# A change to a kernel

A Trainium2 kernel in raw Bass. Each change is traced through the code before it is run; then its result is given, and at the end why.

## The inputs

From the reference program:

~~~python
D_MODEL = 1024
BATCH = 1
SEQ = 512
DEPTH = 1
N_META = 16
EPS = 1e-6
D_FF = 2816
MLA_HEADS = 8
MLA_Q_RANK = 256
MLA_KV_RANK = 128
MLA_NOPE = 64
MLA_ROPE = 32
MLA_V = 64
ROPE_THETA = 10000.0
Q_BLOCK = 128
GDN_HEADS = 8
GDN_DK = 64
GDN_DV = 64
CONV_K = 4
CHUNK = 64
SPLITS = (MLA_Q_RANK, MLA_KV_RANK, MLA_ROPE,
          GDN_HEADS * GDN_DK, GDN_HEADS * GDN_DK, GDN_HEADS * GDN_DV,
          GDN_HEADS, GDN_HEADS, GDN_HEADS * GDN_DV,
          D_MODEL, D_MODEL)
D_IN = sum(SPLITS)
GDN_CONV_CH = 2 * GDN_HEADS * GDN_DK + GDN_HEADS * GDN_DV
HEAD_DIM = 64
D_MIX = D_MODEL
A_HEADS = D_MIX // 2 // HEAD_DIM
A_KV = A_HEADS // 4
B_HEADS = D_MIX // 2 // HEAD_DIM
B_KV = B_HEADS // 4
D_A = A_HEADS * HEAD_DIM
D_B = B_HEADS * HEAD_DIM
KV_A = A_KV * HEAD_DIM
KV_B = B_KV * HEAD_DIM
N_HEADS_TOTAL = A_HEADS + B_HEADS
SWA_WINDOW = 128
ATTN_BLOCK = 128
CMP_LEN = 32
CMP_STRIDE = 16
CMP_HIDDEN = 256
SEL_LEN = 64
SEL_TOPK = 16
NSA_WINDOW = 512
NSA_Q_CHUNK = 32
def setup_inputs(seed=0):
    out = dict(first_inputs(seed))
    for name, value in second_inputs(seed + 1).items():
        if name != "x":
            out[name + "_2"] = value
    return out
def setup_inputs(seed=0):
    import zlib
    import numpy as np
    out = dict(_drawn_inputs(seed))
    spreads = {}
    factors = {'ffn1_norm': 5.821,
     'mix_norm': 4.563,
     'q_norm': 8.0,
     'kv_norm': 8.0,
     'gdn_norm': 7.908,
     'ffn2_norm': 7.483,
     'final_norm': 2.902,
     'b_ada_2': 8.0,
     'norm_gain_2': 5.818,
     'b_nsa_gate_2': 8.0,
     'q_gain_a_2': 8.0,
     'k_gain_a_2': 8.0,
     'sinks_2': 49.783,
     'q_gain_b_2': 8.0,
     'k_gain_cmp_2': 8.0,
     'k_gain_sel_2': 8.0,
     'k_gain_win_2': 8.0,
     'cmp_pos_k_2': 8.0,
     'cmp_pos_v_2': 3.282,
     'w_cmp_k1_2': 5.766,
     'w_cmp_k2_2': 5.322,
     'rel_bias_2': 4.322}
    for name, (base, spread) in spreads.items():
        noise = np.random.default_rng([zlib.crc32(name.encode()), seed]).standard_normal(out[name].shape)
        drawn = base * np.exp(spread * noise) if base else spread * noise
        out[name] = __import__('jax').numpy.asarray(drawn.astype(out[name].dtype))
    for name, factor in factors.items():
        out[name] = (out[name] * factor).astype(out[name].dtype)
    return out
~~~

## The kernel

This version passes the check below. Parts that the changes do not touch are left out, as marked.

~~~python
import math
from contextlib import ExitStack
import numpy as np
import concourse.bass as bass
from concourse import mybir
P = 128
D_MODEL, SEQ, N_META, D_FF = 1024, 512, 16, 2816
EPS = 1e-6
KD = D_MODEL // P
T1 = N_META + SEQ
HT = T1 // 2
NH = 8
FJ = D_FF // P
FH = FJ // 2
QT = SEQ // P
CH = 64
# ... lines 17 to 51 left out
for _name, _c in [("ident", 128), ("ones", 128), ("bones", 128), ("cos", T1), ("sin", T1),
                  ("mA", 256), ("mB", 256), ("cneg", 4 * NCMP), ("c01", 4 * NCMP), ("i64", CH),
                  ("mlater", CH), ("hs", 4 * NH), ("hm", 64), ("lvl", LEVELS * CH), ("sel", 4 * 128),
# ... lines 55 to 59 left out
def build(nc, io):
# ... lines 61 to 66 left out
    def at(name, shape, dtype, off):
        return nc.alloc_sbuf_tensor_at(name, shape, dtype, offset=off)
# ... lines 69 to 73 left out
    def place(name, shape, dtype=f32):
# ... lines 75 to 77 left out
        return at(name, shape, dtype, off)
# ... lines 79 to 86 left out
    MOD = place("MOD", [P, 24])
    CST = place("CST", [P, 8])
# ... lines 89 to 91 left out
    NSINK = place("NSINK", [P, NH])
# ... lines 93 to 96 left out
    def region(start, *items):
        off, out = start, []
        for name, shape, dtype in items:
            out.append(at(name, shape, dtype, off))
# ... lines 101 to 107 left out
    RSTD, SQ, _ = region(a_u, ("RSTD", [P, T1], f32), ("SQ", [P, KD, T1], f32))
    _, _, GH, GL, TANH, SILU, GF, ADA, SILUC, JUNK, SILUT, _ = region(
# ... lines 110 to 113 left out
    GHS, GLS, _ = region(a_u + size([P, T1]) + size([P, 48]), ("GHS", [P, FH, SEQ], f32r), ("GLS", [P, FH, SEQ], f32r))
# ... lines 115 to 119 left out
    RQ, RK, _ = region(a_u + 8 * size([P, T1]) + size([P, 3, T1]), ("RQ", [P, T1], f32), ("RK", [P, T1], f32))
# ... lines 121 to 129 left out
    CHM, _ = region(a_qk, ("CHM", [P, 2, P], f32r))
# ... lines 131 to 134 left out
    GSQ, _ = region(a_tr - size([P, 8, T1]), ("GSQ", [P, 8, T1], f32))
    TR, a_prc = region(a_tr, ("TR", [40, 4, NROW], f32))
    EU, _ = region(a_tr, ("EU", U3, f32))
    PRC, GPB, _ = region(a_prc, ("PRC", [P, 12, NROW], f32), ("GPB", [P, NU], f32))
# ... lines 139 to 145 left out
    VTANH, _ = region(arena + 2 * size(U3), ("VTANH", [P, 4, T1], f32))
# ... lines 147 to 150 left out
    VN, _ = region(a_qk + 3 * size(U3), ("VN", [P, 2, 4, CH], f32))
    UL2, UH2, _ = region(a_prc + 12 * size([P, NROW]) - 2 * size([P, KD, SEQ]), ("UL2", [P, KD, SEQ], f32r),
                         ("UH2", [P, KD, SEQ], f32r))
    GOH, GOL, OSQ, OR, ZT, _ = region(
# ... lines 155 to 159 left out
    P2, VT, DT, OC, a_oc = region(
        a_v, ("P2", [P, 21, SEQ], f32), ("VT", [P, QT, TOKEN_COLS], f32),
        ("DT", [P, 16, 256], f32), ("OC", [P, QT, SEQ], f32))
    W1K, _ = region(a_v + 13 * size([P, SEQ]), ("W1K", [P, 16, 256], f32))
    W1V, _ = region(a_oc - size([P, QT, SEQ]) - size([P, 16, 256]), ("W1V", [P, 16, 256], f32))
    XP, _ = region(a_oc - size([P, QT, SEQ]), ("XP", [P, 2, 16, 64], f32))
    HTN, HCT, _ = region(a_oc, ("HTN", [P, 256], f32), ("HCT", [P, 256], f32))
    CPT, _ = region(a_oc, ("CPT", [NCMP, 2, NH, P], f32))
# ... lines 168 to 171 left out
    KSQ, KRS, _ = region(a_psq, ("KSQ", [P, 32], f32), ("KRS", [P, 32], f32))
    PSQ, PRS = (TAB[:, TABS[x]:TABS[x] + 2 * SEQ].rearrange("p (a b) -> p a b", a=2) for x in ("cos", "lvl"))
    CPB, _ = region(a_v, ("CPB", [P, 4 * NH, NCMP], f32))
    YH, YL, _ = region(arena, ("YH", [P, KD, SEQ], f32r), ("YL", [P, KD, SEQ], f32r))
    PB2, PTS2, NM2, RS2, RI2, NMF, YW, _ = region(
        a_oc, ("PB2", [P, 2, 2, SEQ], f32), ("PTS2", [P, 2, 2, SEQ], f32), ("NM2", [P, 12 * NH], f32),
        ("RS2", [P, 12 * NH], f32), ("RI2", [P, 12 * NH], f32), ("NMF", [P, 2, 16], f32),
        ("YW", [P, SEQ], f32))
    OB, YF, _ = region(a_v, ("OB", [P, SEQ], f32), ("YF", [P, SEQ], f32))
    DSB = KEEP[:, 0:SEQ]
    RIX = PSQ[:, 0, :]
    PS = ctx.enter_context(nc.psum_tensor("PS", [P, 8, 512], f32))
# ... lines 184 to 217 left out
    def load_h(eng, i):
        ks = slice(i * KD // 2, (i + 1) * KD // 2)
# ... lines 220 to 242 left out
    s_ps, max_rdy, exp_rdy = sem("scores_in_psum"), sem("max_ready"), sem("exp_ready")
# ... lines 244 to 284 left out
    U0, I0, G0 = 4 * NH, 4 * QT, QT
# ... lines 286 to 296 left out
    def stream(eng, name, body, straight=False, first=0):
        n0, count = START[name], COUNT[name]
        at_ = ORDER.index(name)
        after = chunk_width(ORDER[at_ + 1], 0) if at_ + 1 < len(ORDER) else 0
        head = 2 if n0 == 0 else first
# ... lines 302 to 309 left out
        if trips > 1:
# ... lines 311 to 315 left out
            done = head + 2 * trips
        else:
            done = head
        for j in range(done, count):
# ... lines 320 to 331 left out
    def runs(b):
        out, r = [], 0
        while r < UB:
            t, n = divmod(b * UB + r, NCH)
            m = min(UB - r, NCH - n)
            out.append((t, n, m, r))
            r += m
        return out
    R8, A8, B8 = slice(32, 32 + NH), slice(64, 64 + NH), slice(96, 96 + NH)
# ... lines 341 to 343 left out
    def pieces(w):
        return [(0, w, 0)] if w <= 512 else [(0, HT, 512 - HT), (HT, HT, 0)]
    def head_pairs():
        out = []
        for qi in range(QT):
            for b, kind in enumerate(("A", "sel", "win")):
                for j in range(4):
                    first = max(qi - 1, 0) if kind == "A" else 0
                    w = P * (qi + 1 - first)
                    out.append(dict(qi=qi, b=b, kind=kind, j=j, first=first, w=w, near=min(w, 2 * P),
# ... lines 354 to 359 stand in the diff
    def scored(i, p):
        return 2 * i + p + 1 if i < WIDE else WIDE + i + 1
    def scores(i, p, a, b):
        x = LATENT[i]
        if x["n"] > SEQ:
            return PS[:, 2 * p:2 * p + 2, :].rearrange("p a b -> p (a b)")[:, a:b]
        return PS[:, 2 * (i % 2) + p, a:b]
    block = ctx.enter_context(nc.Block())
    @block.sync
    def _(sp):
# ... lines 370 to 389 left out
        def spread_rows():
# ... lines 391 to 394 left out
            for i, (t, landed) in enumerate(((EU, kx_ld), (QX, qx_ld))):
# ... lines 396 to 399 left out
                                 bass.AP(io["rows"].tensor, (NH * i + p) * NROW, [[0, CH], [2 * NROW, 4], [1, NROW]]))\
# ... lines 401 to 416 left out
    def _(pool):
# ... lines 418 to 427 left out
        for h in (2, 6, 3, 7):
            rows = slice(32 * (h % 4), 32 * (h % 4) + 32)
# ... lines 430 to 465 left out
        pool.dma_start(DT[:, :, :], bass.AP(io["rev"].tensor, 127, [[383, P], [P * 384, 16], [1, 256]]))\
# ... lines 467 to 471 left out
        def gated(y, f, qi, ys):
            sl = slice(P * qi, P * (qi + 1))
            G2(tiles4(y[:, :]), tiles4(y[:, :]), P2[:, 13 + f:17 + f, sl], ALU.mult).then_inc(ot_f, 1)
            pool.wait_ge(ot_hi, G0 + ys)
            G2(YL[:, f:f + 4, sl], tiles4(y[:, :]), YH[:, f:f + 4, sl].bitcast(f32), ALU.subtract).then_inc(ot_lo, 1)
        for qi in range(QT):
# ... lines 478 to 489 left out
    def _(pe):
        mm = nc.tensor.matmul
        def mm3(out, slot, c, hi, lo, first, last, w=P):
            mm(out, WHI[:, slot, c:c + w], hi, start=first, stop=False)
            mm(out, WLO[:, slot, c:c + w], hi, start=False, stop=False)
            return mm(out, WHI[:, slot, c:c + w], lo, start=False, stop=last)
        def square_sums(v):
            c0, w = NORMS[v]
            if v in SUMMED:
                turn, wide = SUMMED[v]
                pe.wait_ge(acc_rdy, sum(1 + KD // SUMMED[x][1] for x in (1, 3, 4)[:turn + 1]))
                for b, (a, n, c) in enumerate(pieces(w)):
# ... lines 502 to 516 left out
        def ffn(f, c0, w):
            hi, lo = parts(3 * f)
            gh, gl = hidden(f)
            for half in range(2):
                def up(n, j, turn, slot, nxt):
# ... lines 522 to 527 left out
                    for k in range(KD):
# ... lines 529 to 533 left out
                        for which in range(2):
                            for b, (a, m, c) in enumerate(pieces(w)):
# ... lines 536 to 539 left out
                def down(n, j, turn, slot, nxt):
                    pe.wait_ge(lo_rdy, n + 2)
                    pe.wait_ge(evac, n - 1)
                    for k in range(FH):
                        pe.wait_ge(gl_rdy, (2 * f + half) * FH + k + 1)
                        for b, (a, m, c) in enumerate(pieces(w)):
# ... lines 546 to 550 left out
                stream(pe, f"f{f + 1}u{half}", up, first=2)
# ... lines 552 to 564 left out
        def project(v, inside=None):
            c0, w = NORMS[v]
            hi, lo = parts(v)
            def body(n, j, turn, slot, nxt):
# ... lines 569 to 572 left out
                for k in range(KD):
# ... lines 574 to 580 left out
                    for t in range(2):
                        for b, (a, m, c) in enumerate(pieces(w)):
# ... lines 583 to 601 left out
        def up_key(t, b0):
            for b, (a, m) in enumerate(spans(0, T1)):
# ... lines 604 to 618 left out
        for b, (a, m) in enumerate(spans(0, T1)):
# ... lines 620 to 640 left out
        def per_token(part):
# ... lines 642 to 648 left out
            else:
                for t in range(4):
                    last = mm(PS[:, 7, P + NCH * t:P + NCH * (t + 1)],
                              TAB[R8, TABS["sel"] + t * P:TABS["sel"] + (t + 1) * P],
                              RW[R8, 2, CH - 1:NROW:CH], start=True, stop=True)
                last.then_inc(gp_ps, 1)
        def cvu(group, u, p):
            t, n = divmod(u, NCH)
            return PRC[CH * p:CH * (p + 1), 4 * group + t, n * CH:(n + 1) * CH]
        def qk_products(b):
            for r in range(UB):
                u = b * UB + r
                for p in range(2):
                    rows = slice(CH * p, CH * (p + 1))
# ... lines 663 to 669 left out
        def v_transposes(b):
# ... lines 671 to 675 left out
            for r in range(UB):
                u = b * UB + r
                for p in range(2):
                    rows = slice(CH * p, CH * (p + 1))
# ... lines 680 to 682 left out
        def latent_attention():
            n = len(LATENT)
            for i in range(n + 3):
                if i < n:
                    x, s = LATENT[i], i % 2
                    if i == WIDE:
                        pe.wait_ge(exp_rdy, 2 * WIDE - 1)
                    elif i > WIDE:
                        pe.wait_ge(exp_rdy, 2 * (i - 1))
                    for p in range(2):
                        h = x["j"] + 4 * p
                        if 0 < i < WIDE:
                            pe.wait_ge(exp_rdy, 2 * (i - 1) + p + 1)
# ... lines 696 to 712 left out
                if 0 <= i - 2 < n:
                    x, s = LATENT[i - 2], i % 2
                    for p in range(2):
                        pe.wait_ge(exp_rdy, 2 * (i - 2) + p + 1)
# ... lines 717 to 748 left out
                        for j in range(4):
                            last = mm(PS[:, 6, P * j:P * (j + 1)], VM[:, 0, P * j:P * (j + 1)], PTM[:, :],
                                      start=False, stop=j == 3)
                    last.then_inc(pv_done, 1)
                if 0 <= i - 2 < n and LATENT[i - 2]["last"]:
                    g = LATENT[i - 2]["g"]
                    pe.wait_ge(ri_rdy, g + 1)
                    pe.wait_ge(pt_rdy, i - 1)
                    for j in range(4):
                        for p in range(2):
                            f = RI1[:, NH * g + 2 * j + p:NH * g + 2 * j + p + 1].to_broadcast([P, CH])
# ... lines 760 to 794 stand in the diff
                    for j in range(4):
# ... lines 796 to 813 stand in the diff
        pe.wait_ge(k_act, 2)
        pe.wait_ge(px_d, 4)
        latent_attention()
        def un(t, u, p):
            return t[CH * p:CH * (p + 1), u, :]
        def half_columns(bank, r, p, lv):
            return PS[CH * p:CH * (p + 1), bank, r * CH // 2:(r + 1) * CH // 2].rearrange("p (g s) -> p g s", s=1 << lv)
        pe.wait_ge(pt_rdy, len(LATENT))
        pe.wait_ge(pc_rdy1, len(LATENT))
        for b in range(1, NB):
# ... lines 824 to 832 left out
        for g in range(NB // SIDE):
            for lv in range(LEVELS):
                for x in range(SIDE):
# ... lines 836 to 845 left out
                    for r in range(UB):
                        u = (SIDE * g + x) * UB + r
                        for p in range(2):
                            rows = slice(CH * p, CH * (p + 1))
# ... lines 850 to 856 left out
                for x in range(SIDE if lv else 0):
# ... lines 858 to 861 left out
                    for r in range(UB):
                        u = b * UB + r
                        for p in range(2):
                            rows = slice(CH * p, CH * (p + 1))
# ... lines 866 to 871 left out
            for x in range(SIDE):
# ... lines 873 to 875 left out
                for r in range(UB):
                    u = b * UB + r
                    for p in range(2):
                        rows = slice(CH * p, CH * (p + 1))
# ... lines 880 to 886 left out
        for n in range(NCH):
            pe.wait_ge(st_rdy, n + 1)
            def tiles(t, p, a):
                return slice(CH * p, CH * (p + 1)), t * NCH + n, slice(CH * a, CH * (a + 1))
# ... lines 891 to 922 left out
        def merge(n, j, turn, slot, nxt):
# ... lines 924 to 930 left out
            else:
                pe.wait_ge(gol_rdy, 2)
                for t, (hi, lo) in enumerate(((OTH, OTL), (GOH, GOL))):
# ... lines 934 to 957 left out
        for c in range(2):
            s = (n + c) % 2
            pe.wait_ge(lo_rdy, n + c + 2)
            for kk in range(4):
                k = 4 * c + kk
                pe.wait_ge(ul_rdy, KD * ROUND[5] + k + 1)
                wc = slice(kk * TOKEN_COLS, (kk + 1) * TOKEN_COLS)
# ... lines 965 to 971 left out
        def compress_hidden():
            pe.wait_ge(xp_rdy, 2)
            pe.wait_ge(w1_ld, 48)
            for lp in range(16):
                for kv, w1 in enumerate((W1K, W1V)):
# ... lines 977 to 997 left out
        def compressed_scores():
            pe.wait_ge(kc_rdy, 1)
            pe.wait_ge(n_n, 2)
            for qi in range(QT):
                for h in range(NH):
                    rows = slice(CH * (h // 4), CH * (h // 4) + CH)
                    c = NCMP * (4 * qi + h % 4)
                    last = mm(PS[:, 6 + h // 4, c:c + NCMP], P2[rows, 2 + h % 4, P * qi:P * (qi + 1)],
# ... lines 1006 to 1085 left out
    def _(act):
        A = nc.scalar.activation
# ... lines 1088 to 1096 left out
        def rstd(out, sums, d, scale=1.0, eps=0):
            chain(A(out, sums, ACT.Ln, bias=CST[0:out.shape[0], eps:eps + 1], scale=scale / d))
            return A(out, out, ACT.Exp, scale=-0.5)
        def ready_for_rstd():
            chain(A(CST[:, 3:4], EPS_AP, ACT.Ln))
        def row_factors(v):
            c0, w = NORMS[v]
            act.wait_ge(ss_done, TURN[v])
            if v == 0:
                r = RSTD[:, :].rearrange("p (b e n) -> p e b n", b=2, e=2)
                for e in range(2):
                    last = A(r[:, e, :, :], PS[:, e:4:2, e * HT:e * HT + T1 // 4], ACT.Ln, bias=CST[:, 0:1],
                             scale=1.0 / D_MODEL)
                chain(last)
                A(RSTD[:, :], RSTD[:, :], ACT.Exp, scale=-0.5).then_inc(rstd_rdy, 1)
                return
            rstd(factors(v)[:, c0:c0 + w], psum(SUMS[v], w), D_MODEL, eps=1 if v == 4 else 0).then_inc(rstd_rdy, 1)
        def high(v, k):
            c0, w = NORMS[v]
            A(parts(v)[0][:, k, 0:w], H[:, k, c0:c0 + w], ACT.Identity, scale=col(GAIN[v], k))\
                .then_inc(uh_rdy, 1)
        def ffn(f, c0, w):
            for half in range(2):
                m0 = f * FJ + half * FH - START[f"f{f + 1}u{half}"]
                def up(n, j, turn, slot, nxt):
# ... lines 1122 to 1129 left out
                    A(TANH[:, slot, 0:w], SILU[:, slot, 0:w], ACT.Tanh, scale=0.5).then_inc(tanh_rdy, 1)
# ... lines 1131 to 1139 left out
                stream(act, f"f{f + 1}u{half}", up, first=2)
# ... lines 1141 to 1162 left out
        A(SILUT[:, :], SILUC[:, :], ACT.Tanh, scale=0.5).then_inc(ct_rdy, 1)
        ready_for_rstd()
        ffn(0, 0, T1)
        def conv_tanh(c):
            for t in (2 * c - 4, 2 * c - 3):
# ... lines 1168 to 1170 left out
                A(CTT[:, t % 2, :], CT[:, t % 2, :], ACT.Tanh, scale=0.5).then_inc(cv_t, 1)
# ... lines 1172 to 1175 left out
        def latents(j):
# ... lines 1177 to 1180 left out
            if j == 4:
                act.wait_ge(gt_d, 1)
                A(TR[R8, 2:4, :], TR[R8, 2:4, :], ACT.Exp).then_inc(gt_a, 1)
                A(CST[R8, 2:3], COL[R8, COLS["alog"]:COLS["alog"] + 1], ACT.Exp).then_inc(gt_a, 1)
                act.wait_ge(gt_a, 2)
                A(TR[R8, 2:4, :], TR[R8, 2:4, :], ACT.Ln, bias=1.0).then_inc(gt_a, 1)
# ... lines 1187 to 1209 left out
        scale = -float(96) ** -0.5
        def copy_query(i, t):
            act.wait_ge(uq_ps, 4 + i + 1)
            for p in range(2):
                A(QH[0:CH, 2 * t + p, :], PS[CH * p:CH * (p + 1), 4 + t, 0:SEQ], ACT.Copy,
                  scale=scale).then_inc(q_act, 1)
# ... lines 1216 to 1224 left out
        for i, rows in enumerate((R8, A8)):
            A(RW[R8, i, PAD:].rearrange("p (b n) -> p b n", b=2), PS[rows, 4:6, 0:HT], ACT.Ln,
              bias=CST[rows, 4 + i:5 + i], scale=64.0 if i == 0 else 1.0).then_inc(l_r, 1)
        chain(A(CST[:, 3:4], EPS_AP, ACT.Exp))
# ... lines 1229 to 1231 left out
        def decayed_keys(b):
            act.wait_ge(pr_rdy, 2 * b + 1 if b else 2)
            for r in range(UB):
                u = b * UB + r
                last = A(KDEC[:, u, :], PS[:, 3 * (b % 2) + 2, r * CH:(r + 1) * CH], ACT.Copy, scale=GPA[:, 4, u:u + 1])
            last.then_inc(kd_rdy, 1)
        def latent_attention():
            n = len(LATENT)
            for i in range(n + 4):
                if 0 <= i - 1 < n:
                    x = LATENT[i - 1]
                    act.wait_ge(exp_rdy, 2 * i)
# ... lines 1244 to 1254 left out
                if i < n:
                    x, s = LATENT[i], i % 2
                    for p in range(2):
                        c = 2 * i + p
                        act.wait_ge(max_rdy, c + 1)
                        A(PB1[:, s, p, 0:x["n"]], scores(i, p, 0, x["n"]), ACT.Exp, bias=NM1[:, c:c + 1],
                          scale=-1.0, accum_out=RS1[:, c:c + 1]).then_inc(exp_rdy, 1)
                if i == n + 1:
                    act.wait_ge(cv_c, 12)
                    A(VTANH[:, :, :], PRC[:, 8:12, PAD:], ACT.Tanh, scale=0.5).then_inc(cv_t, 4)
# ... lines 1265 to 1272 left out
                if i in (6, 10):
                    t0 = 8 if i == 6 else 10
                    act.wait_ge(cv_c, t0)
                    for t in (t0, t0 + 1):
                        A(CT1[:, t - t0, :], PRC[:, t, PAD - 3:PAD - 3 + T1], ACT.Copy,
                          scale=col("conv", 4 * t)).then_inc(cv_m, 1)
                if i == 6:
                    act.wait_ge(gt_d, 8)
                    A(GPB[:, :], GPA[:, 3, :], ACT.Exp).then_inc(gp_x, 1)
                    A(GPA[:, 1:3, :], GPA[:, 1:3, :], ACT.Exp).then_inc(gp_x, 1)
                    A(GPA[:, 4, :], GPA[:, 4, :], ACT.Exp).then_inc(gp_x, 1)
                if 7 <= i < 7 + NB:
                    b = i - 7
                    act.wait_ge(px_d, 11 + b)
                    A(units(EU, b), units(EU, b), ACT.Exp).then_inc(eu_a, 1)
                if 11 <= i < 11 + NB:
                    b = i - 11
                    act.wait_ge(px_d, 29 + b)
                    A(units(IX, b), units(IX, b), ACT.Exp).then_inc(it_a, 1)
                if 0 <= i - 4 < n and LATENT[i - 4]["last"]:
                    qi = LATENT[i - 4]["qi"]
                    act.wait_ge(ot_f, LATENT[i - 4]["g"] + 1)
# ... lines 1295 to 1336 stand in the diff
                    y = YF if x["kind"] == "A" else OB
                    A(YH[:, f:f + 4, P * x["qi"]:P * (x["qi"] + 1)],
                      y[:, :].rearrange("p (f q) -> p f q", f=4), ACT.Copy).then_inc(ot_hi, 1)
        latent_attention()
        for b in range(1, NB):
            decayed_keys(b)
        A(GB[:, :, :], QX[:, :, :], ACT.Exp).then_inc(gq_rdy, 1)
        n = START["z"]
        hi_part(n, n % 2, n // 2, WIDTH["z"])
        for g in range(NB // SIDE):
# ... lines 1347 to 1361 left out
        def z_tanh(c):
            act.wait_ge(evac, START["z"] + c + 1)
            A(OSQ[:, 2 * c:2 * c + 2, :], ZT[:, 2 * c:2 * c + 2, :], ACT.Tanh, scale=0.5).then_inc(zt_rdy, 1)
# ... lines 1365 to 1369 left out
        for t, b in ((0, 2), (2, 6)):
            last = A(OR[:, t:t + 2, :], PS[:, b:b + 2, 0:SEQ], ACT.Ln, bias=CST[:, 0:1], scale=1.0 / CH)
        chain(last)
        A(OR[:, :, :], OR[:, :, :], ACT.Exp, scale=-0.5).then_inc(or_rdy, 1)
# ... lines 1374 to 1376 left out
        def merge(n, j, turn, slot, nxt):
# ... lines 1378 to 1381 left out
            if slot == 1:
                act.wait_ge(evac, n)
                A(TG[:, :, :], TG[:, :, :], ACT.Tanh, scale=0.5).then_inc(tg_rdy, 1)
# ... lines 1385 to 1387 left out
        stream(act, "mg", merge, first=2)
# ... lines 1389 to 1399 left out
        for k in range(KD):
            act.wait_ge(uf_rdy, k + 1)
            A(UHS[:, k, :], SQ[:, k, N_META:T1], ACT.Identity, bias=MOD[:, k:k + 1]).then_inc(uh_rdy, 1)
        act.wait_ge(rev_st, 32)
        row_factors(5)
        def head_squares(c):
# ... lines 1406 to 1409 left out
            A(PSQ[:, 0:w, :], P2[:, 2 * c + 2:2 * c + 2 + w, :], ACT.Square).then_inc(n_sq, 1)
# ... lines 1411 to 1416 left out
        def gate_tanh(c):
# ... lines 1418 to 1423 left out
            A((PRS if c % 2 else PSQ)[:, a:a + w, :], P2[:, 2 * c + a:2 * c + a + w, :], ACT.Tanh, scale=0.5).then_inc(z_t, 1)
        def value_places():
            act.wait_ge(evac, START["wi"] + 1)
            for g in range(2):
                rows = slice(CH * g, CH * (g + 1))
                A(XC[0:CH, 1, g, :], P2[rows, 1, :], ACT.Copy)
                last = A(XC[CH:P, 1, g, 0:SEQ - 1], P2[rows, 1, 1:SEQ], ACT.Copy)
            last.then_inc(xv_rdy, 1)
        def compress_tanh():
            act.wait_ge(hc_ps, 1)
            A(HTN[:, :], PS[:, 6, 0:256], ACT.Tanh, scale=0.5).then_inc(hc_t, 1)
# ... lines 1435 to 1439 left out
        def compressed_exp():
            act.wait_ge(cs_z, 1)
            A(CPB[:, :, :], CPB[:, :, :], ACT.Exp).then_inc(cs_e, 1)
# ... lines 1443 to 1448 left out
        def compressed_copy(qi):
            act.wait_ge(co_ps, qi + 1)
            A(OC[:, qi, :], PS[:, 2 + qi % 2, :], ACT.Copy, scale=0.5).then_inc(co_rdy, 1)
        def into_heads(n, j, turn, slot, nxt):
            next_hi(n, turn, slot, nxt)
            if j == 0:
                act.wait_ge(bg_d, 1)
                A(GATE[:, :, :], GATE[:, :, :], ACT.Tanh, scale=0.5).then_inc(bg_a, 1)
# ... lines 1457 to 1489 left out
    def _(dve):
        V = nc.vector
# ... lines 1492 to 1523 left out
        def ada(m, slot, turn):
# ... lines 1525 to 1527 left out
            STT(JUNK[:, :], ADA[:, slot, :], 0.5, SILUC[:, :], ALU.mult, ALU.mult,
                accum_out=MOD[:, bass.ds(m, 1)] if not isinstance(m, int) else MOD[:, m:m + 1])\
                .then_inc(ada_used, 1)
        def ffn(f, c0, w):
            gh, gl = hidden(f)
            for half in range(2):
# ... lines 1534 to 1579 left out
                stream(dve, f"f{f + 1}u{half}", up, first=2 if n0 == START["f1u0"] else 0)
# ... lines 1581 to 1749 left out
        scale = -float(96) ** -0.5
# ... lines 1751 to 1753 left out
        for r in range(2):
            STT(ROT[:, r, :], PS[:, r, 0:SEQ], scale, cos[:, N_META:T1], ALU.mult, ALU.mult)
            last = STT(ROT[:, 2 + r, :], PS[:, 2 + r, 0:SEQ], scale, sin[:, N_META:T1], ALU.mult, ALU.mult)
        last.then_inc(rot_rdy, 1)
        dve.wait_ge(rot_rdy, 1)
        for h in (0, 4, 1, 5):
            rows = slice(32 * (h % 4), 32 * (h % 4) + 32)
            last = TT(QH[CH:96, h, :], ROT[rows, h // 4, :], ROT[rows, 2 + h // 4, :], ALU.add)
        chain(last)
        for i, t in enumerate((1, 0, 3)):
# ... lines 1764 to 1771 left out
        def meta_latents():
            for i, c in enumerate((CHI, CLO)):
# ... lines 1774 to 1810 left out
        def latent_attention():
            n = len(LATENT)
            for i in range(n + 6):
                if i < n:
                    x, s = LATENT[i], i % 2
                    w = x["n"]
                    def minima(p):
# ... lines 1818 to 1820 left out
                        V.tensor_tensor_reduce(z, z, tab("mB", P, 2 * P), 1.0, NMF1[:, c:c + 1], ALU.add, ALU.min,
                                               NM1[:, c:c + 1]).then_inc(max_rdy, 1)
# ... lines 1823 to 1838 left out
                if 0 <= i - 1 < n and LATENT[i - 1]["last"]:
                    g = LATENT[i - 1]["g"]
                    sums = RS1[:, NH * g:NH * (g + 1)]
                    dve.wait_ge(exp_rdy, 2 * i)
# ... lines 1843 to 1859 left out
                if 0 <= i - 5 < n and LATENT[i - 5]["last"]:
                    qi = LATENT[i - 5]["qi"]
                    sl = slice(P * qi, P * (qi + 1))
                    dve.wait_ge(ot_hi, LATENT[i - 5]["g"] + 1)
                    TT(OTL[:, 0:4, sl], OTF1[:, :].rearrange("p (f q) -> p f q", f=4),
                       OTH[:, 0:4, sl].bitcast(f32), ALU.subtract).then_inc(ot_lo, 1)
                if i >= n + 2 and i < n + 4:
                    delta_products(i - n - 2)
                if 0 <= i - 3 < n and LATENT[i - 3]["last"]:
                    g = LATENT[i - 3]["g"]
                    dve.wait_ge(pv_done, i - 2)
                    dve.wait_ge(den_rdy, g + 1)
                    TT(OTF1[:, :], PS[:, 6, :], DSB1[:, :], ALU.mult).then_inc(o_free, 1)
# ... lines 1873 to 1885 stand in the diff
                        V.tensor_reduce(NMF[:, :, fars], PS[:, 2 - 2 * s:4 - 2 * s, 0:w - near], AX.X, ALU.min)\
                            .then_inc(far_rdy, 1)
# ... lines 1888 to 1903 stand in the diff
                           NM2[:, NH * g:NH * (g + 1)].rearrange("p (j a) -> p j a", a=2),
# ... lines 1905 to 1915 stand in the diff
                        V.reciprocal(ri, rs).then_inc(ri_rdy, 1)
                    else:
                        chain(V.reciprocal(ri, rs))
                        gate = GATE[:, qi, :].rearrange("p (a j b) -> p b j a", a=2, j=4)[:, x["b"], :, :]
# ... lines 1920 to 1926 stand in the diff
                    V.tensor_copy(PTS2[:, i % 2, 1, 0:w], PS[:, 5, 0:w]).then_inc(pc_rdy1, 1)
                if i == n + 4:
# ... lines 1929 to 1936 stand in the diff
                    if x["kind"] == "A" and qi:
                        dve.wait_ge(ot_lo, G0 + 2 * qi - 1)
                    if x["kind"] == "sel" and qi:
                        dve.wait_ge(ot_lo, G0 + 2 * qi)
                    out = dict(A=YF, sel=OB, win=YW)[x["kind"]]
                    TT(out[:, :], PS[:, 6, :], DSB, ALU.mult).then_inc(o_free, 1)
                    if i == n + 2:
                        dve.wait_ge(o_free, G0 + g + 1)
                        dve.wait_ge(ob_rdy, 2 * qi + 1)
                        TT(OB[:, :], OB[:, :], YW[:, :], ALU.add).then_inc(ob_rdy, 1)
                        dve.wait_ge(ob_rdy, 2 * qi + 2)
                        TT(tiles4(OB[:, :]), tiles4(OB[:, :]), P2[:, 17:21, P * qi:P * (qi + 1)], ALU.mult)\
# ... lines 1949 to 2031 left out
        def delta_normed(c):
            sl = slice(2 * c, 2 * c + 2)
            STT(OR[:, sl, :], pair_rows(TTT)[:, sl, PAD + N_META:], col("gdn"), OR[:, sl, :], ALU.mult, ALU.mult)\
                .then_inc(dve_chain, 1)
            chain.n += 1
        def delta_gated(c):
            sl = slice(2 * c, 2 * c + 2)
            dve.wait_ge(zt_rdy, c + 1)
            chain(STT(ZT[:, sl, :], OSQ[:, sl, :], 1.0, ZT[:, sl, :], ALU.add, ALU.mult))
            STT(OR[:, sl, :], OR[:, sl, :], 0.5, ZT[:, sl, :], ALU.mult, ALU.mult).then_inc(gof_rdy, 1)
        def delta_low(c):
            sl = slice(2 * c, 2 * c + 2)
            dve.wait_ge(goh_rdy, c + 1)
            TT(GOL[:, sl, :], OR[:, sl, :], GOH[:, sl, :].bitcast(f32), ALU.subtract).then_inc(gol_rdy, 1)
# ... lines 2046 to 2075 left out
        stream(dve, "mg", merge, first=2)
# ... lines 2077 to 2089 left out
        tokens = slice(N_META, T1)
# ... lines 2091 to 2105 left out
        def head_norms(c):
            dve.wait_ge(n_r, c + 1)
            for t in range(2 if c < 5 else 1):
                last = STT(P2[:, 2 * c + 2 + t, :], P2[:, 2 * c + 2 + t, :], col(gains[2 * c + t]), PRS[:, t, :],
                           ALU.mult, ALU.mult)
            last.then_inc(n_n, 1)
        def gate_silu(c):
            dve.wait_ge(z_t, c - 5)
            a, w = (1, 1) if c == 6 else (0, 1 if c == 10 else 2)
            z = P2[:, 2 * c + a:2 * c + a + w, :]
            STT(z, (PRS if c % 2 else PSQ)[:, a:a + w, :], 1.0, z, ALU.add, ALU.mult).then_inc(z_s, 1)
        def key_places():
            dve.wait_ge(evac, START["wi"] + 1)
            for g in range(2):
                rows = slice(CH * g, CH * (g + 1))
                V.tensor_copy(XC[0:CH, 0, g, :], P2[rows, 0, :])
                last = V.tensor_copy(XC[CH:P, 0, g, 0:SEQ - 1], P2[rows, 0, 1:SEQ])
# ... lines 2123 to 2166 left out
        def compressed_softmax():
# ... lines 2168 to 2176 left out
            for g in range(2):
                rows = slice(16 * g, 16 * g + 16)
# ... lines 2179 to 2183 left out
        def bias_tiles():
            dve.wait_ge(dt_ld, 32)
            for h in range(NH):
                TT(DT[:, h, :], DT[:, h, :], tab("mA", 0, 256), ALU.add)
                last = STT(DT[:, 8 + h, :], DT[:, 8 + h, :], B31[:, 8 + h:9 + h], tab("mB", 0, 256),
# ... lines 2189 to 2191 left out
        def into_heads(n, j, turn, slot, nxt):
            into(n, j, turn, slot, nxt)
            if j == 0:
                dve.wait_ge(bg_a, 1)
                chain(TS(GATE[:, :, :], GATE[:, :, :], 1.0, 0.5, ALU.add, ALU.mult))
                chain(TS(NSINK[:, :], col("sink", 0, 8), -1.0, None, ALU.mult))
# ... lines 2198 to 2224 left out
        into = project(P2, SEQ, 2, inside=inside)
# ... lines 2226 to 2229 left out
        V.tensor_copy(VT[:, :, :], PS[:, 4:8, 0:TOKEN_COLS]).then_inc(evac, 1)
        dve.wait_ge(evac, n + 2)
        TT(GATE[:, :, :], VT[:, :, 384:408], col("bg", 0, 24).unsqueeze(1).to_broadcast([P, QT, 24]),
# ... lines 2233 to 2238 left out
        V.tensor_copy(P2[:, 20, :], PS[:, 4 * (n % 2), 0:SEQ]).then_inc(evac, 1)
# ... lines 2240 to 2255 left out
def tables():
# ... lines 2257 to 2290 left out
    sel = np.zeros((72, 4 * P), np.float32)
    for h in range(NH):
        sel[h, P * (h // 2) + CH * (h % 2):P * (h // 2) + CH * (h % 2 + 1)] = 1
    sel[32:40] = sel[64:72] = sel[0:8]
    put("sel", sel)
# ... lines 2296 to 2305 left out
def pairs(t):
# ... lines 2307 to 2310 left out
def lay_out(x):
# ... lines 2312 to 2315 left out
    for f in (1, 2):
        g, u, d = (tiled(x[f"ffn{f}_w_{n}"][0]) for n in ("gate", "up", "down"))
        for half in range(2):
            js = slice(half * FH, (half + 1) * FH)
# ... lines 2320 to 2326 left out
    a["w1"] = pairs(tiled(np.concatenate([w[:, 0:384], misc, w[:, 416:1952]], axis=1)))
    a["z"] = pairs(tiled(w[:, 1968:2480]))
# ... lines 2329 to 2341 left out
    a["wo"] = pairs(tiled(x["w_out"][0]))
    w = x["w_in_2"][0]
    at = np.cumsum([0, 512, 128, 128, 512, 512, 128, 128, 128, 128, 128, 128, 512, 24])
    qa, ka, va, za, qb, kc, vc, ks, vs, kw, vw, zb, gb = (w[:, at[i]:at[i + 1]] for i in range(13))
# ... lines 2346 to 2348 left out
    a["wi"], a["wt"] = pairs(t[:20]), t[20:21]
# ... lines 2350 to 2352 left out
    a["wo2"] = pairs(tiled(np.concatenate([by_pairs(wo[0:512]), by_pairs(wo[512:1024])], axis=0)))
# ... lines 2354 to 2377 left out
def program(nc, shapes):
    io = {n: nc.dram_tensor("in_" + n, s, mybir.dt.float32, kind="ExternalInput").ap()
          for n, s in shapes.items()}
    io["rev"] = nc.dram_tensor("rev", [16, P, 384], mybir.dt.float32).ap()
    io["rows"] = nc.dram_tensor("rows", [2, NH, NCH * CH], mybir.dt.float32).ap()
    io["rev0"] = nc.dram_tensor("rev0", [16], mybir.dt.float32).ap()
    io["out"] = nc.dram_tensor("out", [KD, P, SEQ], mybir.dt.float32, kind="ExternalOutput").ap()
# ... lines 2385 to 2394 left out
~~~

## The check

Each version is built for the chip and then run in the instruction-level simulator with its race detector on. The run must end, and the outputs must be finite and agree with the reference within bounds. A version can fail by a data race, a semaphore race, a deadlock, NaN or inf, wrong values, a read of memory that it has not written, or a refusal by the build. The simulator fills memory that was never written with NaN and refuses most reads of bytes that still belong to an earlier tile. The race detector takes semaphore waits and drains, with what follows from them, as order. Queue order serves between TensorE's matmuls and transposes, except in the row-tile case below; on another engine it does not order a compute instruction's write after an earlier compute instruction's read, whatever the distance. It also counts as data races, when nothing orders them, two engines on one PSUM bank and 32-partition quadrant, reads included; two matmuls from different row tiles of one tiling mode into one bank and quadrant; and two Pool instructions in which different Q7 cores both read or both write the same 16 partitions, the cores being counted from each operand's start partition. A wait on an engine's compute instruction covers its earlier compute instructions. Most reads of SBUF or PSUM bytes last written under another tensor's name are refused, padding included.

## Change 1, to the kernel above

~~~diff
--- before.py
+++ after.py
@@ -354,6 +354,15 @@
                                     group=3 * qi + b, last=j == 3))
         return out
     PAIRS = head_pairs()
+    def pair_steps():
+        out, k = [], 0
+        while k < len(PAIRS):
+            x = PAIRS[k]
+            m = SEQ // x["w"] if x["w"] <= 2 * P else 1
+            out.append(dict(x, pairs=PAIRS[k:k + m], m=m, at=k, done=k + m, last=PAIRS[k + m - 1]["last"]))
+            k += m
+        return out
+    STEPS = pair_steps()
     LATENT = [dict(g=g, qi=QT - 1 - g, j=j, w=P * (QT - g), n=N_META + P * (QT - g), last=j == 3)
               for g in range(QT) for j in range(4)]
     WIDE = sum(x["n"] > SEQ for x in LATENT)
@@ -760,35 +769,36 @@
                             last = mm(PS[CH * p:CH * (p + 1), 7, P * j:P * (j + 1)], f, IDENT, start=True, stop=True)
                     last.then_inc(den_ps, 1)
         def pair_attention():
-            n = len(PAIRS)
+            n = len(STEPS)
             for i in range(n + 3):
                 if i < n:
-                    x, s = PAIRS[i], i % 2
+                    x, s = STEPS[i], i % 2
                     if i >= 2:
-                        pe.wait_ge(exp_rdy, U0 + 2 * (i - 1))
+                        pe.wait_ge(exp_rdy, U0 + 2 * STEPS[i - 2]["done"])
                     elif i == 1:
                         pe.wait_ge(evac, START["wo2"])
-                    for c in range(0, x["w"], 256):
-                        m = min(256, x["w"] - c)
-                        for p in range(2):
-                            rows = slice(CH * p, CH * (p + 1))
-                            a = P * x["first"] + c
-                            q = 6 + x["j"] if x["kind"] == "A" else 2 + x["j"]
-                            last = mm(PS[:, 2 - 2 * s + p, c:c + m], P2[rows, q, P * x["qi"]:P * (x["qi"] + 1)],
-                                      P2[rows, 10 + x["b"], a:a + m], start=True, stop=True)
+                    for e, y in enumerate(x["pairs"]):
+                        for c in range(0, x["w"], 256):
+                            m = min(256, x["w"] - c)
+                            for p in range(2):
+                                rows = slice(CH * p, CH * (p + 1))
+                                a, o = P * x["first"] + c, e * x["w"] + c
+                                q = 6 + y["j"] if x["kind"] == "A" else 2 + y["j"]
+                                last = mm(PS[:, 2 - 2 * s + p, o:o + m], P2[rows, q, P * x["qi"]:P * (x["qi"] + 1)],
+                                          P2[rows, 10 + x["b"], a:a + m], start=True, stop=True)
                     last.then_inc(s_ps, 1)
                 if 0 <= i - 2 < n:
-                    x, s = PAIRS[i - 2], i % 2
+                    x, s = STEPS[i - 2], i % 2
                     for p in range(2):
-                        pe.wait_ge(exp_rdy, U0 + 2 * (i - 2) + p + 1)
+                        pe.wait_ge(exp_rdy, U0 + 2 * x["at"] + x["m"] * (p + 1))
                         if i >= 3:
                             pe.wait_ge((pt_rdy, pc_rdy1)[p], I0 + i - 2)
-                        for t in range(x["w"] // P):
+                        for t in range(x["m"] * x["w"] // P):
                             last = nc.tensor.transpose(PS[:, 4 + p, t * P:(t + 1) * P],
                                                        PB2[:, s, p, t * P:(t + 1) * P], IDENT)
                         last.then_inc(pt_ps, 1)
-                if 0 <= i - 2 < n and PAIRS[i - 2]["last"]:
-                    g = PAIRS[i - 2]["group"]
+                if 0 <= i - 2 < n and STEPS[i - 2]["last"]:
+                    g = STEPS[i - 2]["group"]
                     pe.wait_ge(rx_rdy, g + 1)
                     if g:
                         pe.wait_ge(den_rdy, G0 + g)
@@ -796,18 +806,20 @@
                         last = nc.tensor.transpose(PS[:, 7, P * j:P * (j + 1)], RIX[:, P * j:P * (j + 1)], IDENT)
                     last.then_inc(den_ps, 1)
                 if 0 <= i - 3 < n:
-                    x, s = PAIRS[i - 3], (i - 3) % 2
+                    x, s = STEPS[i - 3], (i - 3) % 2
                     pe.wait_ge(pt_rdy, I0 + i - 2)
                     pe.wait_ge(pc_rdy1, I0 + i - 2)
                     if x["j"] == 0 and x["group"]:
                         pe.wait_ge(o_free, G0 + x["group"])
                     tiles_ = x["w"] // P
-                    for t in range(tiles_):
-                        for p in range(2):
-                            rows = slice(CH * p, CH * (p + 1))
-                            v = VT[:, x["first"] + t, P * x["b"] + CH * p:P * x["b"] + CH * (p + 1)]
-                            last = mm(PS[rows, 6, P * x["j"]:P * (x["j"] + 1)], v,
-                                      PTS2[:, s, p, t * P:(t + 1) * P], start=t == 0, stop=t == tiles_ - 1)
+                    for e, y in enumerate(x["pairs"]):
+                        for t in range(tiles_):
+                            for p in range(2):
+                                rows = slice(CH * p, CH * (p + 1))
+                                v = VT[:, x["first"] + t, P * x["b"] + CH * p:P * x["b"] + CH * (p + 1)]
+                                o = (e * tiles_ + t) * P
+                                last = mm(PS[rows, 6, P * y["j"]:P * (y["j"] + 1)], v,
+                                          PTS2[:, s, p, o:o + P], start=t == 0, stop=t == tiles_ - 1)
                     last.then_inc(pv_done, 1)
         pe.wait_ge(kr_rdy, NH)
         pe.wait_ge(kv_rdy, 6)
@@ -1295,42 +1307,44 @@
                     A(OTH[:, 0:4, P * qi:P * (qi + 1)], OTF1[:, :].rearrange("p (f q) -> p f q", f=4),
                       ACT.Copy).then_inc(ot_hi, 1)
         def pair_attention():
-            n = len(PAIRS)
+            n = len(STEPS)
             ys = 0
             for i in range(n + 5):
-                if 0 <= i - 2 < n and PAIRS[i - 2]["last"]:
-                    g = PAIRS[i - 2]["group"]
+                if 0 <= i - 2 < n and STEPS[i - 2]["last"]:
+                    g = STEPS[i - 2]["group"]
                     act.wait_ge(ri_rdy, G0 + g + 1)
                     if g:
                         act.wait_ge(den_ps, G0 + g)
                     A(RIX.rearrange("q (c d) -> q c d", c=NH), along(RI2[:, NH * g:NH * (g + 1)], NH), ACT.Copy)\
                         .then_inc(rx_rdy, 1)
                 if 0 <= i - 2 < n:
-                    w = PAIRS[i - 2]["w"]
+                    w = STEPS[i - 2]["m"] * STEPS[i - 2]["w"]
                     act.wait_ge(pt_ps, U0 + 2 * (i - 2) + 1)
                     if i >= 4:
                         act.wait_ge(pv_done, I0 + i - 3)
                     A(PTS2[:, i % 2, 0, 0:w], PS[:, 4, 0:w], ACT.Copy).then_inc(pt_rdy, 1)
-                if 0 <= i - 2 < n and PAIRS[i - 2]["last"]:
-                    g = PAIRS[i - 2]["group"]
+                if 0 <= i - 2 < n and STEPS[i - 2]["last"]:
+                    g = STEPS[i - 2]["group"]
                     act.wait_ge(den_ps, G0 + g + 1)
                     if g:
                         act.wait_ge(o_free, G0 + g)
                     A(DSB, PS[:, 7, :], ACT.Copy, scale=0.5).then_inc(den_rdy, 1)
                 if i < n:
-                    x, s = PAIRS[i], i % 2
+                    x, s = STEPS[i], i % 2
                     for p in range(2):
-                        c = NH * x["group"] + 2 * x["j"] + p
-                        act.wait_ge(max_rdy, U0 + 2 * i + p + 1)
                         if i >= 2:
                             act.wait_ge(pt_ps, U0 + 2 * (i - 2) + p + 1)
-                        A(PB2[:, s, p, 0:x["w"]], PS[:, 2 - 2 * s + p, 0:x["w"]], ACT.Exp, bias=NM2[:, c:c + 1],
-                          scale=-1.0, accum_out=RS2[:, c:c + 1]).then_inc(exp_rdy, 1)
+                        act.wait_ge(max_rdy, U0 + 2 * x["at"] + x["m"] * (p + 1))
+                        for e, y in enumerate(x["pairs"]):
+                            c = NH * x["group"] + 2 * y["j"] + p
+                            sl = slice(e * x["w"], (e + 1) * x["w"])
+                            A(PB2[:, s, p, sl], PS[:, 2 - 2 * s + p, sl], ACT.Exp, bias=NM2[:, c:c + 1],
+                              scale=-1.0, accum_out=RS2[:, c:c + 1]).then_inc(exp_rdy, 1)
                     if x["last"] and x["kind"] == "A":
                         act.wait_ge(sink_s, x["qi"] + 1)
                         A(SNK[:, 8:16], SNK[:, 0:8], ACT.Exp).then_inc(sink_e, 1)
-                if 0 <= i - 4 < n and PAIRS[i - 4]["last"] and PAIRS[i - 4]["kind"] != "sel":
-                    x = PAIRS[i - 4]
+                if 0 <= i - 4 < n and STEPS[i - 4]["last"] and STEPS[i - 4]["kind"] != "sel":
+                    x = STEPS[i - 4]
                     ys += 1
                     f = 0 if x["kind"] == "A" else 4
                     act.wait_ge(ot_f, G0 + ys)
@@ -1873,13 +1887,13 @@
                     dve.wait_ge(o_free, g + 1)
                     dve.sem_inc(ot_f, 1)
         def pair_attention():
-            n = len(PAIRS)
+            n = len(STEPS)
             fars = 0
             def tiles4(ap):
                 return ap.rearrange("p (f q) -> p f q", f=4)
             for i in range(n + 6):
                 if i < n:
-                    x, s = PAIRS[i], i % 2
+                    x, s = STEPS[i], i % 2
                     w, near = x["w"], x["near"]
                     dve.wait_ge(s_ps, I0 + WIDE + i + 1)
                     if w > near:
@@ -1888,16 +1902,17 @@
                         fars += 1
                         dve.wait_ge(far_rdy, I0 + WIDE + fars)
                     for p in range(2):
-                        h = x["j"] + 4 * p
-                        c = NH * x["group"] + 2 * x["j"] + p
-                        z = PS[:, 2 - 2 * s + p, w - near:w]
-                        first = NSINK[:, h:h + 1] if x["kind"] == "A" else NMF[:, p, fars - 1:fars] if w > near else 3.0e38
-                        bias = DT[:, (h if x["kind"] == "A" else 8 + h), 2 * P - near:2 * P]
-                        V.tensor_tensor_reduce(z, z, bias, 1.0, first, ALU.add, ALU.min, NM2[:, c:c + 1])\
-                            .then_inc(max_rdy, 1)
+                        for e, y in enumerate(x["pairs"]):
+                            h = y["j"] + 4 * p
+                            c = NH * x["group"] + 2 * y["j"] + p
+                            z = PS[:, 2 - 2 * s + p, (e + 1) * w - near:(e + 1) * w]
+                            first = NSINK[:, h:h + 1] if x["kind"] == "A" else NMF[:, p, fars - 1:fars] if w > near else 3.0e38
+                            bias = DT[:, (h if x["kind"] == "A" else 8 + h), 2 * P - near:2 * P]
+                            V.tensor_tensor_reduce(z, z, bias, 1.0, first, ALU.add, ALU.min, NM2[:, c:c + 1])\
+                                .then_inc(max_rdy, 1)
                     if x["last"] and x["kind"] == "A":
                         g = x["group"]
-                        dve.wait_ge(max_rdy, U0 + 2 * i + 2)
+                        dve.wait_ge(max_rdy, U0 + 2 * x["done"])
                         if x["qi"] > 0:
                             dve.wait_ge(sink_e, x["qi"])
                         TT(SNK[:, 0:8].rearrange("p (j a) -> p j a", a=2),
@@ -1905,11 +1920,11 @@
                            col("sink", 0, 8).rearrange("p (a j) -> p j a", a=2), ALU.add).then_inc(sink_s, 1)
                 if i < 2:
                     gate_silu(9 + i)
-                if 0 <= i - 1 < n and PAIRS[i - 1]["last"]:
-                    x = PAIRS[i - 1]
+                if 0 <= i - 1 < n and STEPS[i - 1]["last"]:
+                    x = STEPS[i - 1]
                     g, qi = x["group"], x["qi"]
                     rs, ri = RS2[:, NH * g:NH * (g + 1)], RI2[:, NH * g:NH * (g + 1)]
-                    dve.wait_ge(exp_rdy, U0 + 2 * i)
+                    dve.wait_ge(exp_rdy, U0 + 2 * x["done"])
                     if x["kind"] == "A":
                         dve.wait_ge(sink_e, qi + 1)
                         chain(TT(rs, rs, SNK[:, 8:16], ALU.add))
@@ -1920,7 +1935,7 @@
                         ri = ri.rearrange("p (j a) -> p j a", a=2)
                         TT(ri, ri, gate, ALU.mult).then_inc(ri_rdy, 1)
                 if 0 <= i - 2 < n:
-                    w = PAIRS[i - 2]["w"]
+                    w = STEPS[i - 2]["m"] * STEPS[i - 2]["w"]
                     dve.wait_ge(pt_ps, U0 + 2 * (i - 2) + 2)
                     if i >= 4:
                         dve.wait_ge(pv_done, I0 + i - 3)
@@ -1929,8 +1944,8 @@
                     dve.wait_ge(ot_hi, G0 + 2 * QT)
                     sl = slice(P * (QT - 1), SEQ)
                     TT(YL[:, 4:8, sl], tiles4(OB[:, :]), YH[:, 4:8, sl].bitcast(f32), ALU.subtract).then_inc(ot_lo, 1)
-                if 0 <= i - 3 < n and PAIRS[i - 3]["last"]:
-                    x = PAIRS[i - 3]
+                if 0 <= i - 3 < n and STEPS[i - 3]["last"]:
+                    x = STEPS[i - 3]
                     g, qi = x["group"], x["qi"]
                     dve.wait_ge(pv_done, I0 + i - 2)
                     dve.wait_ge(den_rdy, G0 + g + 1)
~~~

### Trace

1. Hunks in order.
 - Hunk 1: new `STEPS`, packing `m` equal-width heads into one 512-column step.
 - PE: scores to banks `2-2s+p`, transposes to banks 4/5, PV to bank 6, denominators to bank 7; waits on `exp_rdy`, `pt_rdy`, `pc_rdy1`, `rx_rdy`, `den_rdy`, `o_free`.
 - ACT: RIX, PTS2 half 0, DSB, exp per head into PB2, YH copy; `pt_ps` wait now precedes `max_rdy`.
 - DVE: minima per (p, e), `NM2`, sink sums, reciprocals, PTS2 half 1, bank 6 multiply.

2. `STEPS` by hand. Widths: qi0 all 128; qi1 all 256; qi2 A 256, sel/win 384; qi3 A 256, sel/win 512. So m is 4, 2, or 1. Steps 0,1,2 are groups 0,1,2; 3-4, 5-6, 7-8 are groups 3,4,5; 9-10 is group 6; 11-14 and 15-18 are 7 and 8; 19-20 is 9; 21-24 and 25-28 are 10 and 11. n=29. Each group holds four pairs and m divides 4, so no step crosses a group. `dict(x, ..., last=...)` legally overrides the key, and the step's `j` is the first head's.

3. Per-head counts. `exp_rdy` and `max_rdy` rise 2m per step, first m for p=0, then m for p=1. The ACT wait `U0 + 2*at + m*(p+1)` for step 0 is 32+4, then 32+8: exactly four p=0 minima, then all. Step 3 (at=12, m=2): 32+26, 32+28. Step 28 (at=47, m=1): 32+95, 32+96. The transpose waits use the same formula for `exp_rdy`. PE score reuse waits `U0+2*STEPS[i-2]["done"]`: at i=2 it is 40, all eight exps of step 0. These close.

4. Per-step counts: `s_ps` 1, `pt_ps` 2, `pt_rdy`, `pc_rdy1` and `pv_done` 1 each. Their waits remain in i: `I0 + WIDE + i + 1`, `U0 + 2*(i-2) + p + 1`, `I0 + i - 2`, `I0 + i - 3`. The single increments fall on the last instruction of each step, so step k still gives base+k+1; `pt_ps` gives base+2k+1 and base+2k+2. `I0=16` and `U0=32` match the 16 LATENT items. `far_rdy` counts only w>256, where m=1; 16 such pairs fit `NMF [P,2,16]`.

5. Scores. Does `o:o+m` leave the bank? e*w+c+m is at most 512. Rows 0-63 always write bank `2-2s`, rows 64-127 the next bank, so different row tiles never share one. Every score matmul is start and stop, and the PSUM page says `first_mm` clears bits and not data, so earlier columns survive. DVE begins after `s_ps` on the last matmul.

6. DVE against ACT on a score bank. Could ACT read p=0's bank while DVE still handles e=3? The `m*(p+1)` threshold needs all m minima of that bank, and the DVE loop is p outer, e inner. DVE is then in the other bank. z is `(e+1)*w-near:(e+1)*w`; for m>1 near equals w, for m=1 it is the old slice. Each e has its own `NM2`, `NSINK` and `DT` column.

7. Exp writes `PB2[:, s, p, sl]` of width w, and `RS2` column c per head. PB2 overwrites a slot that step i-2's transposes read: `pt_ps U0+2*(i-2)+p+1` closes it. CPT shares those first bytes; its last PE readers come before the scores on the PE queue, and `s_ps` then `max_rdy` carries that order to ACT, whatever width is written.

8. Transposes, copies, PV. Width `m*w` is 512, 384 or 512 and fits bank 4 or 5. Tile `(e*tiles_+t)*P` matches the packed position: step 3, e=1, t=1 reads column 384, head 1's second key tile. PV accumulates each (head, p) over t from `start=t==0`; the next head's start clears only bits of finished columns. The two p halves lie in different quadrants. PTS2 slot reuse at i waits `pv_done I0+i-3`, step i-4's PV.

9. Groups now end on successive steps. Can that close a cycle? Take i=3. ACT makes RIX for g=1: `ri_rdy` came from DVE at i=2, `den_ps G0+1` from PE at i=2. PE then meets `rx_rdy 2` and `den_rdy G0+1` (ACT at i=2), sends `den_ps`, runs PV of step 0, `pv_done`. DVE at i=3 multiplies group 0, gives `o_free G0+1`. ACT, after its bank 4 copy, waits for `o_free G0+1` before writing DSB. DVE's preceding waits at i=3 need PE scores, transposes and PV of this i, and only ACT work that comes before ACT's wait for `o_free G0+1`. No cycle. At i=4 the same holds with g=2.

10. Single buffers at that distance. RIX is guarded by `den_ps G0+g`, bank 7 by `den_rdy G0+g`, DSB by `o_free G0+g`, bank 6 by `if x["j"] == 0 and x["group"]` with `o_free G0+group`. For step 1 the PV at PE i=4 needs `o_free G0+1`, given at DVE i=3. All depend on group numbers, not step distance.

11. RIX is `PSQ[:, 0, :]`, and its first write moves from i=5 to i=2. `gate_silu(10)` reads PSQ[:, 0] on DVE at i=1. Is the write ordered after it? At i=1 the DVE issues `gate_silu(9 + i)` before the reciprocal of group 0, whose `ri_rdy` increment ACT waits for; a wait on a compute instruction covers the earlier compute instructions of that engine. Closed. Bank 7's first denominator write, now at PE i=2, follows the `evac` wait at i=1, which covers the VT evacuation.

12. YF, OB and YW. YF for qi1 is written at DVE i=7 after `ot_lo G0+1`, fed by ACT's YH copy at i=4 and Pool. OB for qi1 is written at i=9 after `ot_lo G0+2`, fed by ACT at i=6. YW at i=11 follows that wait. Pool's wait `ot_hi G0+ys` meets ACT at i=4 and 6, whose `o_free` waits there (`G0+2`, `G0+3`) come from DVE at i=4, 5 without Pool, and whose `ot_f G0+ys` wait Pool answers before it waits for `ot_hi`. YF and OB overlie P2 tiles 0 and 1 and also CPB, all read only by the earlier compression steps.

13. Sinks: DVE waits `max_rdy U0+2*done`, then `sink_s`; ACT's SNK exp at the same i answers; DVE's next i waits `sink_e qi+1`. Reciprocals wait `exp_rdy U0+2*done`, every RS2 column of the group.

14. The tail: i==n+2 is step 28's finish, i==n+4 the last YL after `ot_hi G0+2QT`. n is the step count on all three engines. Pool counts `ot_hi` by qi. The lines calling these functions, the earlier norm waits and the `wo2` waits are left out; a wait there on the old step totals would hang, but no printed line has one.

15. Weighing: indices, banks, counts and single buffers all close. The riskiest new access is the early RIX write over PSQ, closed by `ri_rdy` behind `gate_silu(10)`. The remaining doubt is an unseen later wait. The forecast is a pass.

Verdict before the run: it passes the check (chance of passing: 87 in 100).

### Result

The version passed the check. It also gave the right result on a Trainium2 chip.

## Why change 1 passed

A near version failed with a data race:

~~~text
PsumBankConflict: PSUM bank conflict (core 0): Activation READ(PS) and the earlier DVE WRITE(PS) both use PSUM bank 2, partitions 0-31, and nothing orders them: the earlier instruction is DVE instruction #1057 and engine Activation is only synchronized with DVE instructions through #1052.
[cut]
~~~

From that version to this one:

~~~diff
--- before.py
+++ after.py
@@ -1335,8 +1335,8 @@
                         if i >= 2:
                             act.wait_ge(pt_ps, U0 + 2 * (i - 2) + p + 1)
+                        act.wait_ge(max_rdy, U0 + 2 * x["at"] + x["m"] * (p + 1))
                         for e, y in enumerate(x["pairs"]):
                             c = NH * x["group"] + 2 * y["j"] + p
                             sl = slice(e * x["w"], (e + 1) * x["w"])
-                            act.wait_ge(max_rdy, U0 + 2 * x["at"] + x["m"] * p + e + 1)
                             A(PB2[:, s, p, sl], PS[:, 2 - 2 * s + p, sl], ACT.Exp, bias=NM2[:, c:c + 1],
                               scale=-1.0, accum_out=RS2[:, c:c + 1]).then_inc(exp_rdy, 1)
~~~

The easiest place to break is a score bank that now holds several heads. DVE rewrites each slice in place (`z, z`) with one `tensor_tensor_reduce` per head, while ACT reads other slices of the same bank. The version holds because ACT waits for `U0 + 2 * x["at"] + x["m"] * (p + 1)` before its first exp of half p. DVE runs p outside e, so that value means all m minima of bank `2 - 2 * s + p` are done and DVE has left the bank.

The near version waited inside the e loop for `x["m"] * p + e + 1`. Head e's own minimum was covered, but the minima of later heads in that bank were not. The message names bank 2, which is `2 - 2 * s + p` for s=0, p=0: an ACT read and DVE write #1057, with ACT synchronized only through #1052. Most likely they are an exp and a later head's minimum, though the message names no operands.

The message and the PSUM page give the deciding rule: two engines on one bank and quadrant need an order even for disjoint columns. Before the change a step held one head per score bank, so `U0 + 2 * i + p + 1` already covered the whole bank. The page measures collisions on trn2 with wrong data; the near version on a chip is not run.

The trace in hindsight. The forecast was right. Step 6 decided it: the `m*(p+1)` threshold needs all m minima of the bank before ACT enters, and the near version's message shows the conflict when it does not. The recount agrees: 29 steps, 16 far pairs, thresholds 32+26 and 32+28 for step 3, and 32+95 and 32+96 for step 28.

Step 7 on the last readers of CPT, step 12 on the readers of P2 tiles 0 and 1, and step 14 on later waits rested partly on left-out lines. The completed run settles step 14's doubt that an unseen wait on old totals would hang. The right result on the chip shows no visible fault there in the run made.

To carry over. When several heads are packed into one PSUM bank, check that the consuming engine waits until the producer has finished every slice of that bank, since a wait for its own slice leaves the other engine in the same bank and quadrant.
